# A change to a kernel

A Trainium2 kernel in raw Bass. Each change is traced through the code before it is run; then its result is given, and at the end why.

## The inputs

From the reference program:

~~~python
D_MODEL = 1024
BATCH = 1
SEQ = 512
DEPTH = 2
GRID_W = 64
CTX_LEN = 256
N_MIXERS = 2
N_SSD_LAYERS = (DEPTH + N_MIXERS - 1) // N_MIXERS
N_ATTN_LAYERS = DEPTH // N_MIXERS
EPS = 1e-6
SSD_EXPAND = 2
D_INNER = SSD_EXPAND * D_MODEL
SSD_HEADDIM = 64
SSD_HEADS = D_INNER // SSD_HEADDIM
SSD_GROUPS = 8
SSD_HPG = SSD_HEADS // SSD_GROUPS
D_STATE = 128
CONV_W = 5
SSD_CHUNK = 128
CONV_DIM = D_INNER + 2 * SSD_GROUPS * D_STATE
SSD_IN_DIM = 2 * D_INNER + 2 * SSD_GROUPS * D_STATE + 2 * SSD_HEADS
HEAD_DIM = 64
N_Q_HEADS = D_MODEL // HEAD_DIM
N_KV_HEADS = 4
Q_PER_KV = N_Q_HEADS // N_KV_HEADS
D_ATTN = N_Q_HEADS * HEAD_DIM
QKV_DIM = (N_Q_HEADS + 2 * N_KV_HEADS) * HEAD_DIM
ROPE_AXIS_DIM = HEAD_DIM // 2
ROPE_THETA = 10000.0
Q_BLOCK = 128
N_EXPERTS = 16
D_EXPERT = D_MODEL
EC_CAPACITY = 2
DEPTH_2 = 1
CHUNK = 64
N_MEM = 256
BRANCH_WIDTH = 512
N_BRANCH = 3
LRU_WIDTH = BRANCH_WIDTH
LRU_BLOCKS = 8
LRU_BLOCK = LRU_WIDTH // LRU_BLOCKS
CONV_WIDTH = 4
LRU_C = 8.0
def setup_inputs(seed=0):
    out = dict(first_inputs(seed))
    for name, value in second_inputs(seed + 1).items():
        if name != "x":
            out[name + "_2"] = value
    return out
def setup_inputs(seed=0):
    import zlib
    import numpy as np
    out = dict(_drawn_inputs(seed))
    spreads = {}
    factors = {'attn_q_norm_w': 8.0,
     'attn_k_norm_w': 8.0,
     'lru_b_a_2': 22.642,
     'lru_b_x_2': 8.0,
     'pool_scale_2': 4.909,
     'b_gate_2': 8.0,
     'g_mix_post_2': 3.454,
     'g_mem_pre_2': 4.44,
     'g_mem_kv_2': 2.959,
     'g_mem_post_2': 13.894,
     'g_ffn_pre_2': 11.422,
     'g_ffn_post_2': 22.021}
    for name, (base, spread) in spreads.items():
        noise = np.random.default_rng([zlib.crc32(name.encode()), seed]).standard_normal(out[name].shape)
        drawn = base * np.exp(spread * noise) if base else spread * noise
        out[name] = __import__('jax').numpy.asarray(drawn.astype(out[name].dtype))
    for name, factor in factors.items():
        out[name] = (out[name] * factor).astype(out[name].dtype)
    return out
~~~

## The kernel

This version passes the check below. Parts that the changes do not touch are left out, as marked.

~~~python
import itertools
from contextlib import ExitStack
import numpy as np
import concourse.bass as bass
from concourse import mybir
F32 = mybir.dt.float32
F32R = mybir.dt.float32r
BF16 = mybir.dt.bfloat16
ALU = mybir.AluOpType
ACT = mybir.ActivationFunctionType
AX = mybir.AxisListType
P = 128
D = 1024
KD = D // P
LAT, CTX = 512, 256
NL, NC = LAT // P, CTX // P
NT = NL + NC
TOK = LAT + CTX
# ... lines 19 to 32 left out
QH, KVH = 16, 4
# ... lines 34 to 48 left out
class Ring:
# ... lines 50 to 65 left out
    def take(self, marks):
        first, before = len(self.ends), self.marks
        for m in marks:
            self.marks += m
            self.ends.append([(self.done, self.marks)])
        return first, before
    def take_cut(self, chunks):
        before, blocks_before, out = self.marks, self.blocks_p, []
        self.done_ahead, self.ahead = self.ahead, 0
        for blocks in chunks:
            if isinstance(blocks, int):
                self.marks += blocks
                self.ends.append([(self.done, self.marks)])
                continue
            for ks, cols, marks in blocks:
                self.marks += marks
                self.blocks_p += 1
                out.append((len(self.ends), ks, cols, self.marks))
            self.ends.append([(self.low_p, self.blocks_p)])
# ... lines 85 to 156 left out
class Stage:
    def __init__(self, env, base):
        self.env = env
        self.at = base
# ... lines 161 to 172 left out
    def sbr(self, name, shape, dtype=F32R):
        self.at = -(-self.at // 8) * 8
        self.at += int(np.prod(shape[1:]))
        return carve_r(self.env, f"{name}_{self.env.stage}", self.at - int(np.prod(shape[1:])), shape, dtype)
    def sem(self, name):
        num = self.bank[self.n]
        self.n += 1
        return self.es.enter_context(self.env.nc.semaphore(f"{name}_{self.env.stage}", num))
# ... lines 181 to 198 left out
def carve_r(env, name, at, shape, dtype=F32R):
    size = int(np.prod(shape[1:]))
    assert at + size <= AREA and at % 8 == 0, (name, at, size)
    env.tiles += 1
    return env.nc.alloc_sbuf_tensor_at(f"{name}_{env.tiles}", shape, dtype, offset=env.area_at + 4 * at)[:]
# ... lines 204 to 215 left out
def setup(env):
    nc, ins = env.nc, env.ins
    with Stage(env, 0) as st:
# ... lines 219 to 224 left out
        at = 0
        for name, n in PARAM_ROWS:
# ... lines 227 to 229 left out
            while done < n:
                k = min(n - done, P - at % P)
                pieces.append((src[done:done + k, :], at // P, at % P, k))
# ... lines 233 to 289 left out
def col(env, name, i=0):
    a = env.col_at[name] + i
    return env.cols[:, a:a + 1]
class Modulate:
    def __init__(self, env, st, chunks, banks, keep=()):
        self.env, self.chunks, self.banks, self.keep = env, chunks, banks, keep
# ... lines 296 to 304 left out
    def end(self, i):
        self.env.ring_.ends.append([(self.env.mod_used, self.m0 + i + 1)])
# ... lines 307 to 323 left out
        env, bank = self.env, self.banks[0]
# ... lines 325 to 358 left out
        env, (layer, c) = self.env, self.chunks[i]
# ... lines 360 to 377 left out
class ModulateFours:
    def __init__(self, env, st, chunks, banks, keep=()):
        self.env, self.chunks, self.banks, self.keep = env, chunks, banks, keep
# ... lines 381 to 390 left out
    def end(self, i):
        self.env.ring_.ends.append([(self.env.mod_used, self.m0 + i + 1)])
# ... lines 393 to 411 left out
        env, bank = self.env, self.banks[0]
# ... lines 413 to 449 left out
        env = self.env
# ... lines 451 to 484 left out
        at = [mod.end(i) for i in range(mod.n)]
# ... lines 486 to 566 left out
def products(pe, out, x, y, start, stop):
    if not isinstance(x, tuple):
        return pe.matmul(out, x, y, start=start, stop=stop)
    for n, (a, b) in enumerate(((x[0], y[0]), (x[0], y[1]), (x[1], y[0]))):
        mm = pe.matmul(out, a, b, start=start and n == 0, stop=stop and n == 2)
    return mm
def norm_turn(env, base, src, hT, groups, width=D, token_out=None, load=None, keep=None, ssd=False, ahead=(), first=None, tiled=False):
    parts = isinstance(hT, tuple)
# ... lines 575 to 769 left out
def ssd_project(env, t, base):
# ... lines 771 to 773 left out
    with Stage(env, base) as st:
        tm = st.sb("token_major", [P, 2, TOK])
# ... lines 776 to 778 left out
        sx = st.sb("x_features", [P, 2, TOK])
# ... lines 780 to 794 left out
        first, at = len(ring.ends), []
        parts = [[(all_k, slice(0, 2 * H), 2)]] + [marked(HALF)] * nz + [[(all_k, slice(f * P, (f + 1) * P), 2) for f in range(4)]] * nx
        m0, b0, blocks = ring.marks, ring.blocks_p, []
        for n, chunk in enumerate(parts):
            blocks += ring.take_cut([chunk])[0]
            if n >= 1:
                at.append(mod.end(n - 1))
# ... lines 802 to 914 left out
        def _(act):
# ... lines 916 to 933 left out
            for f in range(ft):
# ... lines 935 to 947 left out
                act.activation(dst[:, LAT:TOK], cv[:, f % 2, LATP:LATP + CTX], ACT.Silu)
# ... lines 949 to 952 left out
        def _(dve):
# ... lines 954 to 970 left out
            def file(f):
# ... lines 972 to 976 left out
                dve.tensor_copy(tm[:, f % 2, HALF:TOK], ps[:, b + 1, 0:2 * P])
# ... lines 978 to 999 left out
def ssd_scan(env, t, base):
# ... lines 1001 to 1004 left out
    for d, order in ((0, (4, 5, 0, 1, 2, 3)), (1, (5, 4, 3, 2, 1, 0))):
        for i, c in enumerate(order):
            steps.append((d, i, c))
# ... lines 1008 to 1286 left out
def project_add(env, base, X, hT, kd, gate=None, norm=None, load=None, out=None, ahead=None):
    ps, ring = env.ps, env.ring_
    nk = -(-kd // KD)
    with Stage(env, base) as st:
# ... lines 1291 to 1300 left out
        pairs = kd // 2
        per = pairs - 1 + NL
        closed = lambda n, j: m0 + n * per + pairs + j
# ... lines 1304 to 1321 left out
        def _(pe):
            for m, (_, ks, cols, _) in enumerate(cuts):
                n, q = m // pairs, m % pairs
                pe.wait_ge(ring.low_p, b0 + m + 1)
                hi, lo = (ring.part(x, m, ks, cols) for x in (ring.hi, ring.lo))
                for j in range(NL):
                    for k in (2 * q, 2 * q + 1):
                        mm = products(pe, ps[:, 4 * n + j, :], tuple(x[:, k, j * P:(j + 1) * P] for x in hT),
                                      (hi[:, k % 2, :], lo[:, k % 2, :]), k == 0, k == kd - 1)
                    if q == pairs - 1 or j == NL - 1:
                        mm.then_inc(ring.done, 1)
        @block.scalar
        def _(act):
# ... lines 1335 to 1345 left out
            for n in range(2):
                for q in range(pairs):
# ... lines 1348 to 1391 left out
def project_add_turn(env, base, X, hT, kd, norm, parts, gain, ahead, keep=None, memory=None):
    ps, ring = env.ps, env.ring_
    with Stage(env, base) as st:
# ... lines 1395 to 1403 left out
        pairs = kd // 2
        per = pairs - 1 + NL
        chunks = [[(slice(k, k + 2), slice(0, HALF), NL if k + 2 == kd else 1) for k in range(0, kd, 2)] for _ in range(2)]
        if memory is not None:
            mh, kT, v, nm = memory
            chunks.append([(ALL_K, tile(f), 1) for f in range(4)])
            chunks.append([(slice(k, k + 2), slice(0, HALF), nm if k + 2 == KD else 1) for k in range(0, KD, 2)])
        cuts, m0, b0 = ring.take_cut(chunks)
        views = {cuts[0][0] + n: ring.view(cuts[0][0] + n, kd if n < 2 else KD, HALF) for n in range(len(chunks))}
        closed = lambda n, j: m0 + n * per + pairs + j
        main, ended = 2 * pairs, m0 + 2 * per
# ... lines 1415 to 1429 left out
        def _(pe):
            def cut_parts(m):
                pe.wait_ge(ring.low_p, b0 + m + 1)
                return tuple(ring.part(x, m, cuts[m][1], cuts[m][2]) for x in (ring.hi, ring.lo))
            def keys(f):
                w = cut_parts(main + f)
                pe.wait_ge(weighed, f // 2 + 1)
                for k in range(KD):
                    mm = products(pe, ps[:, f // 2, f % 2 * nm * P:(f % 2 + 1) * nm * P], tuple(x[:, k, :] for x in w),
                                  tuple(x[:, k, :] for x in mh), k == 0, k == KD - 1)
                mm.then_inc(ring.done, 1)
            def values(b):
                w = cut_parts(main + 4 + b)
                for t in range(nm):
                    if b == 0:
                        pe.wait_ge(weighed, t + 3)
                    for k in (2 * b, 2 * b + 1):
                        mm = products(pe, ps[:, 2 + t, :], tuple(x[:, k, t * P:(t + 1) * P] for x in mh),
                                      tuple(x[:, k % 2, :] for x in w), k == 0, k == KD - 1)
# ... lines 1449 to 1460 left out
            for m in range(main):
                n, q = m // pairs, m % pairs
                hi, lo = cut_parts(m)
                for j in range(NL):
                    for k in (2 * q, 2 * q + 1):
                        mm = products(pe, ps[:, 4 * n + j, :], tuple(x[:, k, j * P:(j + 1) * P] for x in hT),
                                      (hi[:, k % 2, :], lo[:, k % 2, :]), k == 0, k == kd - 1)
                    if q == pairs - 1 or j == NL - 1:
# ... lines 1469 to 1486 left out
        def _(act):
# ... lines 1488 to 1506 left out
            def keys_leave(b):
                act.wait_ge(ring.done, ended + 2 * b + 2)
                act.activation(flat(kT[:, 2 * b:2 * b + 2, :]), ps[:, b, :], ACT.Copy).then_inc(keys_out, 1)
            act.activation(junk[:, 0:1], env.ones[:, 0:1], ACT.Sqrt)
            m = ring.done_ahead
            for n in range(2):
                for q in range(pairs):
# ... lines 1514 to 1599 left out
def gate_out(env, base, y, rstd, parts, X, gates, load):
    ps, ring = env.ps, env.ring_
    order = list(reversed(range(NT)))
    kd, pairs = 2 * KD, KD
    per = pairs - 1 + NT
    with Stage(env, base) as st:
# ... lines 1606 to 1614 left out
        gain = lambda m, q: col(env, "ssd_norm_w", 2 * (m % pairs) + q)
# ... lines 1616 to 1635 left out
        def _(pe):
# ... lines 1637 to 1648 left out
            def product(m, i):
                _, ks, cols, _ = cuts[m]
                hi, lo = (ring.part(x, m, ks, cols) for x in (ring.hi, ring.lo))
                q = m % pairs
                for k in (2 * q, 2 * q + 1):
                    mm = products(pe, ps[:, i, :], tuple(x[:, k, :] for x in parts[i]), (hi[:, k % 2, :], lo[:, k % 2, :]),
# ... lines 1655 to 1668 left out
            for m in range(CUTS, 2 * pairs):
                n, q = m // pairs, m % pairs
                pe.wait_ge(ring.low_p, b0 + m + 1)
                for i in range(NT):
# ... lines 1673 to 1675 left out
                    if q == pairs - 1 or i == NT - 1:
                        mm.then_inc(ring.done, 1)
        @block.scalar
        def _(act):
# ... lines 1680 to 1701 left out
            for m in range(CUTS, 2 * pairs):
                cut(m)
        @block.vector
        def _(dve):
# ... lines 1706 to 1718 left out
            def leave(n):
                h = slice(n * HALF, (n + 1) * HALF)
                for i in range(NT):
                    dve.wait_ge(ring.done, m0 + n * per + pairs + i)
# ... lines 1723 to 1740 left out
            for m in range(CUTS, pairs + CUTS - 1):
# ... lines 1742 to 1745 left out
            for m in range(pairs + CUTS - 1, 2 * pairs):
# ... lines 1747 to 1950 left out
def experts_columns(env, layer, X, nt, stream):
# ... lines 1952 to 1956 left out
    with Stage(env, 0) as st:
# ... lines 1958 to 1971 left out
        used, read = st.sem("inputs_used"), st.sem("outputs_used")
        a_s, c_s, z_s = st.sem("latent_a_done"), st.sem("context_sums_done"), st.sem("context_rows_done")
# ... lines 1974 to 1980 left out
        def released(n):
            e, c = divmod(n, CHUNKS)
            return (used, 2 * e + c // 2 + 1) if c < 4 else (read, 2 * e + c - 3)
# ... lines 1984 to 2024 left out
        def _(pe):
# ... lines 2026 to 2035 left out
            def inputs(e, c):
# ... lines 2037 to 2055 left out
                else:
                    if ctx:
                        of_contexts().then_inc(c_s, 1)
                    of_latents(0).then_inc(a_s, 1)
                    mm = of_latents(1)
                mm.then_inc(used, 1)
            turn_gathered(0)
            for e in range(E):
# ... lines 2064 to 2078 left out
                pe.wait_ge(h_s, e + 1)
                for j in range(4):
                    tr = pe.transpose(ps[:, G, j * P:(j + 1) * P], h[:, j * P:(j + 1) * P], env.ident[:])
                tr.then_inc(t_s, 1)
                if e:
                    pe.wait_ge(y_s, e)
                    if ctx:
                        pe.wait_ge(yc_s, e)
                for c in range(2):
                    stream.wait(pe, CHUNKS * e + 4 + c)
                    w = stream.view(CHUNKS * e + 4 + c)
                    if ctx:
                        pe.wait_ge(hTc_s, e + 1)
                        for j in (0, 2):
                            mm = groups(Z, R, [hTc[:, j + q, c * R:(c + 1) * R] for q in range(2) for n in range(2)],
                                        [w[:, j + q, half(n)] for q in range(2) for n in range(2)], (c, j) == (0, 0), (c, j) == (1, 2))
                        if c == 1:
                            mm.then_inc(z_s, 1)
                    pe.wait_ge(hT_s, e + 1)
                    for j in range(4):
                        mm = groups(Y, L, [hT[:, j, c * L:(c + 1) * L]] * 2, [w[:, j, half(n)] for n in range(2)],
                                    (c, j) == (0, 0), (c, j) == (1, 3))
                    mm.then_inc(read, 1)
        @block.scalar
        def _(act):
            def gathered_out(e):
                act.wait_ge(turned, e + 1)
                for k in range(KD):
                    for u, (o, m) in enumerate(segs):
                        a = k % 4 * S + o
                        last = act.activation(xg[:, k * S + o:k * S + o + m], ps[:, T + k // 4, a:a + m], ACT.Identity,
                                              scale=env.modc[:, 3, u, k:k + 1], bias=env.modc[:, 2, u, k:k + 1])
                    if k % 4 == 3:
                        last.then_inc(x_s, 1)
            gathered_out(0)
            for e in range(E):
                if ctx:
                    act.wait_ge(c_s, e + 1)
                    act.activation(gc, ps[2 * R:4 * R, C, :], ACT.Copy)
                    act.activation(sc, ps[0:2 * R, C, :], ACT.Silu).then_inc(sc_s, 1)
                act.wait_ge(a_s, e + 1)
                act.activation(sa, ps[:, A, :], ACT.Silu).then_inc(sa_s, 1)
                act.wait_ge(t_s, e + 1)
                act.activation(flat(hT), ps[:, G, :], ACT.Copy).then_inc(hT_s, 1)
                if e + 1 < E:
                    gathered_out(e + 1)
                if ctx:
                    act.wait_ge(z_s, e + 1)
                    act.activation(odd, ps[2 * R:4 * R, Z, :], ACT.Copy).then_inc(odd_s, 1)
        @block.vector
        def _(dve):
            dve.wait_ge(g2_in, a1 * 2)
            for e in range(E):
                if ctx:
                    dve.wait_ge(sc_s, e + 1)
                    dve.tensor_tensor(sc, sc, gc, ALU.mult).then_inc(hc_s, 1)
                dve.wait_ge(sa_s, e + 1)
                dve.wait_ge(used, 2 * (e + 1))
                dve.tensor_tensor(h, ps[:, G, :], sa, ALU.mult).then_inc(h_s, 1)
                if ctx:
                    dve.wait_ge(tc_s, e + 1)
                    dve.tensor_copy(flat(hTc), ps[:, C, 0:8 * R]).then_inc(hTc_s, 1)
                if e >= 2:
                    dve.wait_ge(added, a0 + a1 * (e - 1))
                dve.wait_ge(read, 2 * e + 2)
                dve.scalar_tensor_tensor(y[e % 2], ps[:, Y, :], env.gates[:, e:e + 1], g2, ALU.mult, ALU.mult).then_inc(y_s, 1)
                if ctx:
                    dve.wait_ge(odd_s, e + 1)
                    dve.tensor_tensor(yc[e % 2], ps[0:2 * R, Z, :], odd, ALU.add)
                    dve.drain()
                    dve.scalar_tensor_tensor(yc[e % 2], yc[e % 2], env.gates_c[:, e:e + 1], g2c, ALU.mult, ALU.mult).then_inc(yc_s, 1)
def experts_combined(env, layer, X, stream):
    ps, ring = env.ps, env.ring_
    L = PICK[0]
    with Stage(env, NL * D) as st:
        xg = st.sb("gathered", [P, KD * L])
        rows_in = [st.sb(f"gathered_rows{i}", [L, D]) for i in range(2)]
        h, hT = st.sb("hidden", [P, HALF]), st.sb("hidden_turned", [P, 4, 2 * L])
        y, g2 = st.sb("pair_rows", [P, 2, HALF]), st.sb("row_gates", [P, HALF])
        tokens_, spread = st.sb("token_numbers", [P, LAT]), st.sb("gates_at_tokens", [P, LAT])
        assert st.at <= AREA - 6 * SLOT
        gathered, g0 = env.gathered, layer * 16 * (E // 2)
        turned, x_s = st.sem("gathered_turned"), st.sem("gathered_ready")
        used, read = st.sem("inputs_used"), st.sem("outputs_used")
        a_s, sa_s, h_s = st.sem("a_done"), st.sem("silu_done"), st.sem("hidden_done")
        t_s, hT_s, y_s = st.sem("hidden_turned"), st.sem("hidden_ready"), st.sem("rows_ready")
        numbered, spread_s, mixed, summed = st.sem("tokens_numbered"), st.sem("gates_spread"), st.sem("pair_mixed"), st.sem("rows_summed")
        g2_in, weight_in = st.sem("row_gates_in"), st.sem("norm_row_in")
        block = st.block()
        A, G, Y, T = 0, 1, 3, 5
        spare = (2, 4, 7)
        half = lambda n: slice(n * HALF, (n + 1) * HALF)
        def released(n):
            e, c = divmod(n, CHUNKS)
            return (used, 2 * e + c // 2 + 1) if c < 4 else (read, 2 * e + c - 3)
        stream.released = released
        @block.sync
        def _(sp):
            sp.wait_ge(gathered[0], g0 + 16)
            for n in range(2):
                cols = slice(5 * D + n * HALF, 5 * D + (n + 1) * HALF)
                sp.dma_start(g2[n * L:(n + 1) * L, :], env.mod_dram[layer, 0, cols].partition_broadcast(L)).then_inc(g2_in, 16)
            stream.load_to(sp, CHUNKS * E)
            sp.wait_ge(*released(CHUNKS * E - CHUNKS * E % len(stream.slots)))
            sp.dma_start(env.norm_row, env.ins["final_norm_w"].partition_broadcast(P)).then_inc(weight_in, 16)
            for n in range(CHUNKS * E - len(stream.slots), CHUNKS * E):
                if n % len(stream.slots) in stream.ring_at:
                    sp.wait_ge(*released(n))
            ring.limit = env.moe_at[layer + 1]
            ring.load_to(sp, len(ring.ends) + SLOTS)
            sp.wait_ge(weight_in, 16)
        @block.gpsimd
        def _(pool):
            for e in range(E):
                if e >= 2:
                    pool.wait_ge(turned, e - 1)
                where = bass.IndirectOffsetOnAxis(ap=env.picks[0:L, e:e + 1], axis=0)
                pool.indirect_dma_start(out=rows_in[e % 2], out_offset=None, in_=env.xn_dram[layer],
                                        in_offset=where).then_inc(gathered[e % 2], 16)
                if e == 1:
                    pool.iota(tokens_, pattern=[[1, LAT]], base=0, channel_multiplier=0,
                              allow_small_or_imprecise_dtypes=True).then_inc(numbered, 1)
        @block.tensor
        def _(pe):
            def groups(bank, x, ws, first, last):
                for i, w in enumerate(ws):
                    mm = pe.matmul(ps[i * L:(i + 1) * L, bank, :], x, w, start=first, stop=last, skip_group_check=True)
                return mm
            def turn_gathered(e):
                pe.wait_ge(gathered[e % 2], g0 + 16 * (e // 2 + 1))
                for k in range(KD):
                    tr = pe.transpose(ps[:, T + k // 4, k % 4 * L:(k % 4 + 1) * L], rows_in[e % 2][:, k * P:(k + 1) * P],
                                      env.ident[0:L, 0:L])
                tr.then_inc(turned, 1)
            def inputs(e, c):
                n = CHUNKS * e + 2 * c
                stream.wait(pe, n)
                stream.wait(pe, n + 1)
                for i, bank in enumerate((A, G)):
                    w = stream.view(n + i)
                    for k in range(4):
                        x = xg[:, (4 * c + k) * L:(4 * c + k + 1) * L]
                        mm = groups(bank, x, [w[:, k, half(q)] for q in range(2)], (c, k) == (0, 0), (c, k) == (1, 3))
                    if (c, i) == (1, 0):
                        mm.then_inc(a_s, 1)
                mm.then_inc(used, 1)
            def mix(p, ts):
                pe.wait_ge(spread_s, p + 1)
                pe.wait_ge(y_s, 2 * p + 2)
                for t in ts:
                    for n in range(2):
                        m = 8 * p + 2 * t + n
                        if m >= len(spare):
                            pe.wait_ge(summed, m - len(spare) + 1)
                        pe.matmul(ps[:, spare[m % len(spare)], :], spread[:, t * P:(t + 1) * P], y[:, n, :],
                                  start=True, stop=True).then_inc(mixed, 1)
            turn_gathered(0)
            for e in range(E):
                pe.wait_ge(x_s, 2 * e + 1)
                if e:
                    pe.wait_ge(hT_s, e)
                inputs(e, 0)
                pe.wait_ge(x_s, 2 * e + 2)
                if e and e % 2 == 0:
                    mix(e // 2 - 1, (0, 1))
                inputs(e, 1)
                if e and e % 2 == 0:
                    mix(e // 2 - 1, (2, 3))
                if e + 1 < E:
                    turn_gathered(e + 1)
                pe.wait_ge(h_s, e + 1)
                for j in range(4):
                    tr = pe.transpose(ps[:, G, j * P:(j + 1) * P], h[:, j * P:(j + 1) * P], env.ident[:])
                tr.then_inc(t_s, 1)
                if e:
                    pe.wait_ge(y_s, e)
                for c in range(2):
                    stream.wait(pe, CHUNKS * e + 4 + c)
                    w = stream.view(CHUNKS * e + 4 + c)
                    pe.wait_ge(hT_s, e + 1)
                    for j in range(4):
                        mm = groups(Y, hT[:, j, c * L:(c + 1) * L], [w[:, j, half(n)] for n in range(2)],
                                    (c, j) == (0, 0), (c, j) == (1, 3))
                    mm.then_inc(read, 1)
            mix(E // 2 - 1, range(NL))
        @block.scalar
        def _(act):
            def gathered_out(e):
                act.wait_ge(turned, e + 1)
                for k in range(KD):
                    last = act.activation(xg[:, k * L:(k + 1) * L], ps[:, T + k // 4, k % 4 * L:(k % 4 + 1) * L], ACT.Identity,
                                          scale=env.modc[:, 3, 0, k:k + 1], bias=env.modc[:, 2, 0, k:k + 1])
                    if k % 4 == 3:
                        last.then_inc(x_s, 1)
            gathered_out(0)
            for e in range(E):
                act.wait_ge(a_s, e + 1)
                act.activation(h, ps[:, A, :], ACT.Silu).then_inc(sa_s, 1)
                act.wait_ge(t_s, e + 1)
                act.activation(flat(hT), ps[:, G, :], ACT.Copy).then_inc(hT_s, 1)
                if e + 1 < E:
                    gathered_out(e + 1)
        @block.vector
        def _(dve):
            def add(p, ts):
                for t in ts:
                    for n in range(2):
                        dve.wait_ge(mixed, 8 * p + 2 * t + n + 1)
                        dve.tensor_tensor(X[:, t, half(n)], X[:, t, half(n)], ps[:, spare[(8 * p + 2 * t + n) % len(spare)], :],
                                          ALU.add).then_inc(summed, 1)
            dve.wait_ge(numbered, 1)
            dve.wait_ge(g2_in, 32)
            for e in range(E):
                p, r = e // 2, e % 2 * L
                if e and r == 0:
                    add(p - 1, (0, 1))
                dve.wait_ge(sa_s, e + 1)
                dve.wait_ge(used, 2 * (e + 1))
                dve.tensor_tensor(h, ps[:, G, :], h, ALU.mult).then_inc(h_s, 1)
                if e and r == 0:
                    add(p - 1, (2, 3))
                rows = slice(r, r + L)
                spot = dve.tensor_scalar(spread[rows, :], tokens_[rows, :], env.tokens[rows, e:e + 1], env.gates[rows, e:e + 1],
                                         ALU.is_equal, ALU.mult)
                if r:
                    spot.then_inc(spread_s, 1)
                dve.wait_ge(read, 2 * e + 2)
                for n in range(2):
# ... lines 2307 to 2328 left out
def project(env, base, jobs, mix=None):
# ... lines 2330 to 2437 left out
def features(h, cols, tok, copies):
    return ALL_K, cols, [(lambda k, w: (w, tuple(x[:, k, tok] for x in h)), cols.stop - cols.start, tok.stop - tok.start, copies)]
def tokens(h, cols, tiles):
    groups = [((lambda k, w, t=t: (tuple(x[:, k, t * P:(t + 1) * P] for x in h), w)), P, cols.stop - cols.start, copies)
# ... lines 2442 to 2448 left out
def attend_masked_pairs(env, base, q, k, v, mask, oT, scale):
    ps = env.ps
    n_units, n_pairs = 4 * NL, 4
    with Stage(env, base) as st:
# ... lines 2453 to 2526 left out
        def _(dve):
# ... lines 2528 to 2538 left out
            def scale_out(m):
# ... lines 2540 to 2543 left out
                dve.tensor_tensor(oT[:, m // 2, a:a + 2 * P], b[:, 0:2 * P], spread[:, m % 2, :], ALU.mult).then_inc(scaled, 1)
# ... lines 2545 to 2656 left out
def attend_pairs(env, base, pairs, keys, scale):
    ps = env.ps
    kt = keys // P
    n_units = NL * len(pairs)
    with Stage(env, base) as st:
# ... lines 2662 to 2685 left out
        def _(pe):
            def scores(n):
                qs, ks = pairs[n // NL][0:2]
# ... lines 2689 to 2709 left out
            def output(n):
                vs, m = pairs[n // NL][2], n // 2
# ... lines 2712 to 2717 left out
                for t in range(kt):
                    for r in range(2):
                        b = r * keys + t * P
                        pe.matmul(ps[rows[r], 6 + m % 2, a:a + P], vs[t], pT[:, n % 2, b:b + P], start=t == 0, stop=t == kt - 1,
# ... lines 2722 to 2737 left out
        def _(act):
# ... lines 2739 to 2750 left out
            def leave(m):
                act.wait_ge(scaled, m + 1)
                p, a = m // 2, m % 2 * 2 * P
                act.activation(pairs[p][3][0][:, a:a + 2 * P], whole[:, m % 2, :], ACT.Copy).then_inc(high, 1)
# ... lines 2755 to 2763 left out
        def _(dve):
# ... lines 2765 to 2787 left out
            def leave(m):
                dve.wait_ge(high, m + 1)
                p, a = m // 2, m % 2 * 2 * P
                hi, lo = (x[:, a:a + 2 * P] for x in pairs[p][3])
# ... lines 2792 to 2804 left out
def project_qkv(env, base, X, mc, q, kv, h, qT, kT):
    ps, ins, ring = env.ps, env.ins, env.ring_
    half = HD // 2
    ns, quarter = [NT * KVH, 32, 32], NL * half
    jobs = [(kv, 0, NT), (q, 0, NL), (q, HALF, NL)]
    with Stage(env, base) as st:
# ... lines 2811 to 2838 left out
        turns = [(kv, g, NT) for g in range(KVH)] + [(q, j, NL) for j in range(QH // 2)]
# ... lines 2840 to 2845 left out
        def evacuate(eng, n):
            dst = kT[:, turns[n][1], :] if turns[n][0] is kv else qT[:, turns[n][1], :]
# ... lines 2848 to 2874 left out
        def _(pe):
# ... lines 2876 to 2905 left out
            for t in range(NT):
                for b in range(4):
# ... lines 2908 to 2913 left out
                    for k in (2 * b, 2 * b + 1):
                        mm = products(pe, ps[:, t, :], tuple(x[:, k, t * P:(t + 1) * P] for x in h),
# ... lines 2916 to 2921 left out
            for j, (_, _, nt) in enumerate(jobs):
                if j == 0:
                    continue
                for b in range(4):
                    pe.wait_ge(ring.low_p, b0 + m + 1)
                    hi, lo = (ring.part(x, m, slice(2 * b, 2 * b + 2), slice(0, HALF)) for x in (ring.hi, ring.lo))
                    for t in range(nt):
# ... lines 2929 to 2931 left out
                        for k in (2 * b, 2 * b + 1):
                            mm = products(pe, ps[:, g % 6, :], tuple(x[:, k, t * P:(t + 1) * P] for x in h),
# ... lines 2934 to 3033 left out
        def _(dve):
# ... lines 3035 to 3091 left out
            k = kv[:, :, 0:KVH * HD]
            scale(0, k, NT, KVH, NT)
            for t in range(NL):
                rope(k, 1, KVH, t)
            for t in range(NL, NT):
                xt = k[:, t, :].rearrange("p (h e) -> p h e", e=HD)
                dve.tensor_tensor(xt, xt, wk.unsqueeze(1).broadcast_to([P, KVH, HD]), ALU.mult)
# ... lines 3099 to 3116 left out
class Gates:
    def __init__(self, env, st, h, chunks, banks, bufs, gs=None):
        ring = env.ring_
        self.env, self.h, self.chunks, self.banks, self.bufs = env, h, chunks, banks, bufs
# ... lines 3121 to 3133 left out
    def products(self, pe, u):
# ... lines 3135 to 3139 left out
        for k in range(KD):
            mm = products(pe, self.env.ps[:, self.banks[u % 2], :], (hi[:, k, :], lo[:, k, :]), tuple(x[:, k, :] for x in self.h),
# ... lines 3142 to 3239 left out
def index_masks(env, base, qi, ki, wi, mask, pooled, yT, r, h, chunks):
    ps = env.ps
    heads, chunk, top_k = 8, 64, 128
    with Stage(env, base) as st:
# ... lines 3244 to 3249 left out
        logit, relu, used = st.sem("logits"), st.sem("relu_done"), st.sem("relu_used")
# ... lines 3251 to 3280 left out
        def _(act):
            def relus(a, b):
                for n in range(a, b):
                    t = n // heads
                    act.wait_ge(logit, n + 1)
                    if n >= 4:
                        act.wait_ge(used, n - 3)
# ... lines 3288 to 3298 left out
        def _(dve):
            dve.tensor_scalar(w8, wi, heads ** -0.5, None, ALU.mult)
            n = 0
            for t in range(NL):
# ... lines 3303 to 3305 left out
                for h in range(heads):
                    dve.wait_ge(relu, n + 1)
                    if h == 0:
                        dve.tensor_scalar(s, r[:, n % 4, 0:keys], w8[:, t, h:h + 1], None, ALU.mult).then_inc(used, 1)
                    else:
                        dve.scalar_tensor_tensor(s, r[:, n % 4, 0:keys], w8[:, t, h:h + 1], s, ALU.mult, ALU.add).then_inc(used, 1)
# ... lines 3312 to 3329 left out
def merge(env, base, branches, acc, merged, memory):
    ps, ring = env.ps, env.ring_
    with Stage(env, base) as st:
        gs = st.sb("gates", [P, 2, 4, LAT])
        tmp = st.sb("gated", [P, 2, LAT])
        used = st.sem("ups_used")
# ... lines 3336 to 3347 left out
        def _(sp):
            for c in range(6):
                if c >= 2:
                    sp.wait_ge(used, 4 * (c - 1))
# ... lines 3352 to 3377 left out
        def _(pe):
# ... lines 3379 to 3384 left out
            for c in range(6):
# ... lines 3386 to 3388 left out
                if c == 3:
                    pe.wait_ge(used, 8)
                if c in (1, 3):
                    turn_memory(c // 2)
                for f in range(4):
                    if c in (1, 3) and f >= 2:
                        pe.wait_ge(mem_low, 4 * (c // 2) + f + 1)
                    if c >= 2:
                        pe.wait_ge(used, 4 * (c - 2) + f + 1)
# ... lines 3398 to 3401 left out
        def _(dve):
# ... lines 3403 to 3411 left out
            for c in range(6):
# ... lines 3413 to 3416 left out
                for f in range(4):
# ... lines 3418 to 3422 left out
                    dve.tensor_tensor(dst, gs[:, c % 2, f, :], ps[:, 4 * (c % 2) + f, :], ALU.mult).then_inc(used, 1)
# ... lines 3424 to 3432 left out
def ffn_hidden(env, base, h, a):
# ... lines 3434 to 3436 left out
    with Stage(env, base) as st:
        sg = st.sb("silu_gate", [P, 4, LAT])
        whole = st.sbr("hidden", [P, 2, LAT], F32)
        act_s, used = st.sem("silu_done"), st.sem("ups_used")
# ... lines 3441 to 3447 left out
        def _(pe):
            for c, m in enumerate(sizes):
                for part in range(2):
                    for f in range(m):
                        if c >= 1:
                            pe.wait_ge(*((act_s, 4 * (c - 1) + f + 1) if part == 0 else (used, 4 * (c - 1) + f + 1)))
# ... lines 3454 to 3456 left out
                        for k in range(KD):
                            mm = products(pe, ps[:, 4 * part + f, :], (hi[:, k, :], lo[:, k, :]), tuple(x[:, k, :] for x in h),
# ... lines 3459 to 3465 left out
        def _(act):
            n = ring.cut_after(act, cuts, views, ring.done_ahead, m0)
            for c, m in enumerate(sizes):
                for f in range(m):
                    act.wait_ge(ring.done, m0 + 8 * c + f + 1)
                    if c >= 1:
                        act.wait_ge(used, 4 * (c - 1) + f + 1)
# ... lines 3473 to 3477 left out
        def _(dve):
            for c, m in enumerate(sizes):
                for f in range(m):
# ... lines 3481 to 3483 left out
                    dve.tensor_tensor(w, sg[:, f, :], ps[:, 4 + f, :], ALU.mult).then_inc(used, 1)
# ... lines 3485 to 3488 left out
def build(nc, ins, out):
    env = Env()
    env.nc, env.ins, env.out, env.stage, env.col_at = nc, ins, out, 0, {}
    def dram(name, shape):
        return nc.dram_tensor(name, shape, F32).ap()
    env.mod_dram = dram("mod_rows_dram", (2, 2, 6 * D))
    env.gate_dram = dram("gate_dram", (24, P, LAT))
    env.rows_dram = dram("rows_dram", (NL, P, D))
    env.xn_dram = [dram(f"normed_rows{i}", (n, D)) for i, n in enumerate((TOK, LAT))]
    env.sum_dram = [dram(f"summed_rows{i}", (n, D)) for i, n in enumerate((TOK, LAT))]
    env.z_dram = dram("z_dram", (NT, P, DI))
    env.x_dram = dram("x_dram", (NT, P, DI))
    env.b_dram = dram("b_dram", (NT, P, G * NS))
    env.bt_dram = dram("bt_dram", (P, G, TOK))
    env.ct_dram = dram("ct_dram", (P, G, TOK))
    def kview(w, cols):
        return w[:, cols].rearrange("(k p) n -> p k n", p=P)
    with ExitStack() as es:
        sb = lambda name, shape: es.enter_context(nc.sbuf_tensor(name, shape, F32))
        env.tiles, env.area_at = 0, -(-nc.sbuf_base // 32) * 32
        env.area = sb("area", [P, AREA])
        env.ring = sb("ring", [P, SLOTS, SLOT])
        env.parts_at = -(-nc.sbuf_base // 32) * 32
        env.parts = sb("weight_parts", [P, 2, CUTS * CUT])
        env.hi = nc.alloc_sbuf_tensor_at("weights_high", [P, CUTS, CUT], F32R, offset=env.parts_at)
        env.lo = nc.alloc_sbuf_tensor_at("weights_low", [P, CUTS, CUT], F32R, offset=env.parts_at + 4 * CUTS * CUT)
        env.cols = sb("param_columns", [P, 3 * P])
        env.ident, env.ones, env.iota = sb("identity", [P, P]), sb("ones", [P, P]), sb("iota", [P, 16])
        env.picks = es.enter_context(nc.sbuf_tensor("picked_rows", [PICKS, E], mybir.dt.uint32))
        env.gates, env.gates_c = sb("picked_gates", [P, E]), sb("picked_context_gates", [2 * PICK[1], E])
        env.tokens = sb("picked_tokens", [P, E])
        env.spots = es.enter_context(nc.sbuf_tensor("picked_half_rows", [P, E], mybir.dt.uint32))
        env.spots_c = es.enter_context(nc.sbuf_tensor("picked_context_half_rows", [2 * PICK[1], E], mybir.dt.uint32))
        env.ident_b = es.enter_context(nc.sbuf_tensor("identity_bf16", [P, P], BF16))
        env.mask_b = es.enter_context(nc.sbuf_tensor("order_mask", [P, 2, P], BF16))
        env.tri = sb("triangles", [P, 4, P])
        env.cond, env.modc = sb("conditions", [P, KD, 2]), sb("modulation_columns", [P, 4, 2, KD])
        env.dtb, env.zero = sb("dt_bias", [P, 2 * H]), sb("zero", [P, 8])
        env.ps = es.enter_context(nc.psum_tensor("ps", [P, 8, HALF], F32))
        env.landed = [es.enter_context(nc.semaphore(f"slot{i}_landed")) for i in range(SLOTS)]
        env.marks = es.enter_context(nc.semaphore("matmul_marks"))
        env.mod_used, env.mods = es.enter_context(nc.semaphore("mod_chunks_used")), 0
        env.x0_in = es.enter_context(nc.semaphore("first_rows_in"))
        env.cut_sems = [es.enter_context(nc.semaphore(n)) for n in ("low_parts_by_pool", "high_parts_by_marks")]
        env.streamed = [[es.enter_context(nc.semaphore(f"layer{n}_chunk{i}_landed")) for i in range(SLOTS + 2 + 6)] for n in range(2)]
        env.gathered = [es.enter_context(nc.semaphore(f"{n}_rows_gathered")) for n in ("even", "odd")]
        env.added = es.enter_context(nc.semaphore("expert_rows_added"))
        banks = []
        for b in range(2):
            held = ExitStack()
            nums = [held.enter_context(nc.semaphore(f"bank{b}_{i}")).num for i in range(32)]
            banks.append((held, nums))
        env.sem_banks = [nums for _, nums in banks]
        for held, _ in banks:
            held.close()
        chunks = []
        halves = lambda w, a, b: [kview(w, slice(c, min(c + HALF, b))) for c in range(a, b, HALF)]
        ada = [halves(ins["ada_w"][i], 0, 6 * D) for i in range(2)]
        chunks += [ada[0][c] for c in (0, 2, 1, 3)]
        w = ins["ssd_in_w"][0]
        nx = DI + 2 * G * NS
        between = ada[0][4:] + ada[1][:4]
        chunks += halves(w, DI + nx, DI + nx + 2 * H)
        for n, chunk in enumerate(halves(w, 0, DI) + halves(w, DI, DI + nx)):
            chunks += [chunk] + between[n:n + 1]
        w = ins["ssd_out_w"][0]
        for n in range(2):
            for c in range(2):
                chunks.append(kview(w[c * D:(c + 1) * D, :], slice(n * HALF, (n + 1) * HALF)))
        moe_at = [len(chunks)]
        qkv = halves(ins["attn_qkv_w"][0], 0, 1536)
        chunks += [qkv[2], qkv[0]] + ada[1][4:6] + [qkv[1]] + ada[1][6:] + halves(ins["attn_out_w"][0], 0, D)
        moe_at.append(len(chunks))
        w = ins["w_in_2"][0]
        chunks += halves(w, 0, 2048) + halves(w, 2048, 2176) + halves(w, 2176, 2688) + halves(w, 2688, 2760)
        for c in range(6):
            a = 2760 + c % 3 * D + c // 3 * HALF
            chunks += halves(w, a, a + HALF)
        for c in range(6):
            chunks += halves(ins["w_branch_2"][0, c % 3], c // 3 * HALF, (c // 3 + 1) * HALF)
        chunks += halves(ins["w_out_2"][0], 0, D)
        chunks += halves(ins["w_mem_kv_2"][0], 0, D) + halves(ins["w_mem_q_2"][0], 0, HALF) + halves(ins["w_mem_o_2"][0], 0, D)
        w = ins["w_ffn_in_2"][0]
        for a in range(0, FF, HALF):
            b = min(a + HALF, FF)
            chunks += halves(w, a, b) + halves(w, FF + a, FF + b)
        w = ins["w_ffn_out_2"][0]
        for n in range(2):
            for a in range(0, FF, D):
                chunks.append(kview(w[a:min(a + D, FF), :], slice(n * HALF, (n + 1) * HALF)))
        moe_at.append(len(chunks))
        env.ring_, env.moe_at = Ring(env, chunks), moe_at
        env.ring_.limit = moe_at[0]
        X = carve(env, 0, [P, NT, D])
        env.norm_row = carve(env, AREA - SLOT, [P, D])
        mc = lambda q, u: (lambda k: env.modc[:, q, u, k:k + 1])
        t = Env()
        t.dt, t.a = carve(env, 0, [P, NT, 2 * H]), carve(env, NT * 2 * H, [P, NT, 2 * H])
        base = 2 * NT * 2 * H
        t.hh, t.hl = (carve_r(env, "h_parts", base + n * KD * TOK, [P, KD, TOK]) for n in range(2))
        xin = [(i, ins["x"][0, i * P:(i + 1) * P, :]) for i in range(NL)]
        xin += [(NL + i, ins["ctx"][0, i * P:(i + 1) * P, :]) for i in range(NC)]
        b1 = base + 2 * KD * TOK
        env.x0, env.xin = carve(env, b1, [P, NT, D]), [src for _, src in xin]
        setup(env)
        prologue(env, b1 + NT * D, (t.hh, t.hl))
        ssd_project(env, t, b1)
        t.y = carve(env, base, [P, NT, DI])
        ssd_scan(env, t, base + NT * DI)
        md = env.mod_dram
        spot = lambda i: NT * D + 4 * D * {5: 2, 4: 3, 3: 4, 2: 1, 1: 0, 0: 5}[i]
        yT = [tuple(carve_r(env, "y_parts", spot(i) + n * DI, [P, 2 * KD, P]) for n in range(2)) for i in range(NT)]
        top, rstd = NT * D + NT * 2 * DI, carve(env, AREA - 8, [P, NT])
        gate_out(env, top, t.y, rstd, yT, X, [md[0, 0, 2 * D:3 * D], md[0, 1, 2 * D:3 * D]], xin)
        moe(env, 0, X, NT, expert_stream(env, 0))
        q, kv = carve(env, NL * D, [P, NL, D]), carve(env, 2 * NL * D, [P, NT, HALF])
        at = 2 * NL * D + NT * HALF
        hp = tuple(carve_r(env, "h_parts", at + n * KD * TOK, [P, KD, TOK]) for n in range(2))
        half = slice(0, HALF)
        qT, kT = carve(env, at, [P, QH // 2, LAT]), carve(env, at + QH // 2 * LAT, [P, KVH, TOK])
        top = AREA - 3 * SLOT - KD * LAT
        assert top >= at + QH // 2 * LAT + KVH * TOK
        project_qkv(env, at + 2 * KD * TOK, X, mc, q, kv, hp, qT, kT)
        oT = carve_r(env, "outputs_high", NL * D, [P, KD, LAT]), carve_r(env, "outputs_low", top, [P, KD, LAT])
        pairs, halves_ = [], [slice(r * HD, (r + 1) * HD) for r in range(2)]
        for p in range(QH // 2):
            g = 2 * p // (QH // KVH)
            vs = [kv[:, t_, KVH * HD + g * HD:KVH * HD + (g + 1) * HD] for t_ in range(NT)]
            pairs.append(([qT[b, p, :] for b in halves_], [kT[b, g, :] for b in halves_], vs, tuple(x[:, p, :] for x in oT)))
        attend_pairs(env, top + KD * LAT, pairs, TOK, HD ** -0.5)
        stream = expert_stream(env, 1)
        project_add(env, 2 * NL * D, X, oT, KD, gate=env.mod_dram[1, 0, 2 * D:3 * D], ahead=lambda sp: stream.load_to(sp, SLOTS + 2))
        moe(env, 1, X, NL, stream)
        NLD = NL * D
        hp = tuple(carve_r(env, "h_parts", (1 + n) * NLD, [P, KD, LAT]) for n in range(2))
        norm_turn(env, 3 * NLD, X, hp, [(0, NL, lambda k: col(env, "g_mix_pre_2", k), None)],
                  ahead=[(ALL_K, tile(f)) for f in range(2)], first=env.norm_row, tiled=True)
        spent = at = 3 * NLD
        part, place = {}, {}
        for name, shape in (("lx", [P, 4, PAD3 + LAT]), ("gate", [P, 4, LAT]), ("pool", [P, 4, PAD15 + LAT]), ("q", [P, 4, LAT]),
                            ("qi", [P, 4, LAT]), ("k", [P, LAT]), ("ki", [P, LAT]), ("v", [P, NL, HD]), ("wi", [P, NL, 8]),
                            ("ya", [P, 4, LAT]), ("yb", [P, 4, LAT]), ("yc", [P, 4, LAT])):
            part[name], place[name] = carve(env, at, shape), at
            at += int(np.prod(shape[1:]))
        all_ = slice(0, LAT)
        def wide(name, pad, func=ACT.Copy):
            def copies(f):
                dst = part[name][:, f, pad:pad + LAT]
                def go(act, s):
                    if pad:
                        act.activation(part[name][:, f, 0:pad], s[:, 0:pad], ACT.Copy, scale=0.0)
                    return act.activation(dst, s, func)
                return go
            return (KD, HALF, [features(hp, tile(f), all_, copies(f)) for f in range(4)])
        vT = carve(env, AREA - LAT, [P, LAT])
        def twice(dst, rows, left):
            def copies(act, s):
                act.activation(dst[0:HD, :], s[0:HD, :], ACT.Copy)
                act.activation(dst[HD:P, :], s[0:HD, :], ACT.Copy)
                return act.activation(left, s[HD:HD + rows, :], ACT.Copy)
            return features(hp, slice(0, HD + rows), all_, copies)
        jobs = [wide("lx", PAD3), wide("gate", 0, ACT.Gelu_apprx_tanh), wide("pool", PAD15), wide("q", 0)]
        jobs.append((KD, 2 * HD, [twice(part["k"], HD, vT[HD:P, :])]))
        jobs.append(wide("qi", 0))
        jobs.append((KD, HD + 8, [twice(part["ki"], 8, vT[0:8, :])]))
        mix = Env()
        mix.wg, mix.ua = carve(env, place["yb"], [P, 2, 4 * P]), carve(env, place["yb"] + 8 * P, [P, 4, LAT])
        mix.lx, mix.pool, mix.softplus = part["lx"], part["pool"], carve(env, AREA - LAT - 8, [P, 4])
        scratch = place["yb"] + 8 * P + 4 * LAT
        project(env, scratch, jobs, mix)
        recurrence(env, scratch, mix.wg, mix.ua, mix.softplus, part["gate"], part["ya"], hp, (0, 1), vT, part["v"], part["wi"])
        mask = carve_r(env, "mask", spent, [P, NL, LAT], BF16)
        index_masks(env, place["yc"], part["qi"], part["ki"], part["wi"], mask, part["pool"], part["yb"], part["gate"], hp,
                    (2, 3, 4, 5))
        attend_masked_pairs(env, place["yc"] + 4 * LAT, part["q"], part["k"], part["v"], mask, part["yc"], HD ** -0.5)
        mT = tuple(carve_r(env, "merged_parts", spent + n * NLD, [P, KD, LAT]) for n in range(2))
        NM = 2
        mem_parts_at = -(-(place["yc"] + 4 * LAT) // 8) * 8
        mh = tuple(carve_r(env, "memory_parts", mem_parts_at + n * NM * D, [P, KD, NM * P]) for n in range(2))
        mem_at = NLD + 4 * LAT * 2 + 2 * LAT + 8
        merge(env, NLD, [part["ya"], part["yb"], part["yc"]], carve(env, spent + 2 * NLD, [P, 4, LAT]), mT,
              (carve(env, mem_at, [P, NM, D]), mh, carve(env, mem_at + NM * D, [P, D]),
               [ins["mem_2"][0, i * P:(i + 1) * P, :] for i in range(NM)]))
        at = 3 * NLD
        qT, kT, v = carve(env, at, [P, 4, LAT]), carve(env, at + 4 * LAT, [P, 4, NM * P]), carve(env, at + 6 * LAT, [P, NM, LAT])
        oT = tuple(carve_r(env, "outputs_parts", at + (8 + 4 * n) * LAT, [P, 4, LAT]) for n in range(2))
        at += 16 * LAT
        project_add_turn(env, 5 * NLD, X, mT, KD, ins["g_mix_post_2"][0], hp, lambda k: col(env, "g_mem_pre_2", k),
                         [(ALL_K, tile(f)) for f in range(2)], memory=(mh, kT, v, NM))
        project(env, at, [(KD, HALF, [features(hp, tile(f), all_, copy_to(qT[:, f, :])) for f in range(4)])])
        heads = [(qT[:, h, :], kT[:, h, :], [v[:, m, h * P:(h + 1) * P] for m in range(NM)], tuple(x[:, h, :] for x in oT)) for h in range(4)]
        attend_heads(env, at, heads, NM * P, P ** -0.5, P)
        project_add_turn(env, at, X, oT, 4, ins["g_mem_post_2"][0], hp, lambda k: col(env, "g_ffn_pre_2", k),
                         [(ALL_K, tile(f)) for f in range(2)], keep=env.rows_dram)
        ah = tuple(carve_r(env, "hidden_parts", 3 * NLD + n * FF // P * LAT, [P, FF // P, LAT]) for n in range(2))
        ffn_hidden(env, 0, hp, ah)
        project_add(env, NLD, X, ah, FF // P, norm=ins["g_ffn_post_2"][0],
                    load=[(i, env.rows_dram[i, :, :]) for i in range(NL)], out=out[0])
_INS = ["x", "c", "ctx", "c_ctx", "ada_w", "ada_b", "norm1_w", "norm2_w", "ssd_in_w", "ssd_conv_w", "ssd_conv_b",
        "ssd_dt_bias", "ssd_A_log", "ssd_D", "ssd_norm_w", "ssd_out_w", "attn_qkv_w", "attn_q_norm_w",
        "attn_k_norm_w", "attn_out_w", "moe_router_w", "moe_w1", "moe_w3", "moe_w2", "final_norm_w", "mem_2",
        "g_mix_pre_2", "w_in_2", "conv_w_2", "conv_b_2", "lru_w_a_2", "lru_b_a_2", "lru_w_x_2", "lru_b_x_2",
        "lru_a_param_2", "w_pool_2", "pool_scale_2", "w_branch_2", "b_gate_2", "w_out_2", "g_mix_post_2",
        "g_mem_pre_2", "g_mem_kv_2", "w_mem_q_2", "w_mem_kv_2", "w_mem_o_2", "g_mem_post_2", "g_ffn_pre_2",
        "w_ffn_in_2", "w_ffn_out_2", "g_ffn_post_2", "rope_cos", "rope_sin"]
def rope_tables():
    row = np.repeat(np.arange(LAT // 64), 64).astype(np.float32)
    column = np.tile(np.arange(64), LAT // 64).astype(np.float32)
    freq = np.float32(10000.0) ** (-np.arange(0, 32, 2, dtype=np.float32) / np.float32(32))
    ang = np.concatenate([row[:, None] * freq, column[:, None] * freq], axis=-1)
    return {"rope_cos": np.cos(ang).astype(np.float32), "rope_sin": np.sin(ang).astype(np.float32)}
_NAMES = _INS[:-2]
# ... lines 3701 to 3715 left out
~~~

## The check

Each version is built for the chip and then run in the instruction-level simulator with its race detector on. The run must end, and the outputs must be finite and agree with the reference within bounds. A version can fail by a data race, a semaphore race, a deadlock, NaN or inf, wrong values, a read of memory that it has not written, or a refusal by the build. The simulator fills memory that was never written with NaN and refuses most reads of bytes that still belong to an earlier tile.

## Change 1, to the kernel above

~~~diff
--- before.py
+++ after.py
@@ -3610,11 +3610,12 @@
         assert top >= at + QH // 2 * LAT + KVH * TOK
         project_qkv(env, at + 2 * KD * TOK, X, mc, q, kv, hp, qT, kT)
         oT = carve_r(env, "outputs_high", NL * D, [P, KD, LAT]), carve_r(env, "outputs_low", top, [P, KD, LAT])
+        qR, kR = carve_r(env, 'qr', at, [P, QH // 2, LAT]), carve_r(env, 'kr', at + QH // 2 * LAT, [P, KVH, TOK])
         pairs, halves_ = [], [slice(r * HD, (r + 1) * HD) for r in range(2)]
         for p in range(QH // 2):
             g = 2 * p // (QH // KVH)
             vs = [kv[:, t_, KVH * HD + g * HD:KVH * HD + (g + 1) * HD] for t_ in range(NT)]
-            pairs.append(([qT[b, p, :] for b in halves_], [kT[b, g, :] for b in halves_], vs, tuple(x[:, p, :] for x in oT)))
+            pairs.append(([qR[b, p, :] for b in halves_], [kR[b, g, :] for b in halves_], vs, tuple(x[:, p, :] for x in oT)))
         attend_pairs(env, top + KD * LAT, pairs, TOK, HD ** -0.5)
         stream = expert_stream(env, 1)
         project_add(env, 2 * NL * D, X, oT, KD, gate=env.mod_dram[1, 0, 2 * D:3 * D], ahead=lambda sp: stream.load_to(sp, SLOTS + 2))
~~~

### Trace

1. The diff has two edits, in one hunk.
 - Added: `qR, kR = carve_r(env, 'qr', at, ...), carve_r(env, 'kr', at + QH // 2 * LAT, ...)`. These are two F32R tensors, [P, 8, 512] and [P, 4, 768], inside the area.
 - Altered: the `pairs` entries take `qR[b, p, :]` and `kR[b, g, :]` in place of the `qT` and `kT` slices. They are read in `scores(n)` of `attend_pairs`. No bank, semaphore or loop count changes.

2. Are the new addresses legal and equal to the old ones? `at = 2 * NL * D + NT * HALF` is 8192 + 3072 = 11264, and 11264 % 8 is 0. The key offset is 11264 + 4096 = 15360, also a multiple of 8. The keys end at 15360 + 3072 = 18432. The existing `assert top >= at + QH // 2 * LAT + KVH * TOK` bounds the same end below `AREA`, so the assertion inside `carve_r` holds. No SBUF grows, because `alloc_sbuf_tensor_at` places a name over existing bytes.

3. Who writes those bytes before the first read? `evacuate` picks `kT[:, turns[n][1], :]` or `qT[:, turns[n][1], :]`. `turns` has four key groups (g = 0..3) and eight query groups (j = 0..7). First trip: g = 0 fills kT group 0, floats 15360 to 16127. A middle trip, j = 3, fills floats 12800 to 13311. Last, j = 7 fills 14848 to 15359. Every chunk of both views gets a writer, under the F32 names. Names do not change the bytes, and F32R is four bytes wide like F32, so bytes that are never written are not exposed.

4. Could a new race appear because the write is under `qT` and the read under `qR`? The kernel is raw, so order comes from semaphores and the stage boundary, not from names. `project_qkv` is called to its end before `attend_pairs`, and the read bytes are unchanged. The stage exit lines are left out, but the change does not touch them. No new access in time is made.

5. Do later tenants of the region matter? The outputs `oT` start at `NL * D` = 4096 and end at 8192, below 11264. The low part starts at `top`, at or above 18432. Neither overlaps the aliases, and `project_add` runs after them. This closes by the numbers.

6. Are the operands legal for TensorE? Both sides of a score product become F32R, so no mixing of F32 and F32R arises. Slices start at partition 0 or 64, with K = 64, as before. Pair 0 uses g = 0, pair 3 uses g = 6 // 4 = 1, pair 7 uses g = 14 // 4 = 3; all are in range. The values `vs` and `pT` keep their types. Whether the builder demands that an F32R operand was rounded by its producer is not shown; here the producers write F32 names. The refusal stays possible but unproved.

7. What happens to the numbers? The kernel's own F32R matmuls never take a plain value: `products` forms x0·y0, x0·y1 and x1·y0 from a high and a low part, three products that would be pointless if one F32R product kept full F32. The attention operands were F32, not split. With the change, each score is a single F32R product of unsplit data, with no low-part correction.

8. Is that loss small enough? The inputs multiply `attn_q_norm_w` and `attn_k_norm_w` by 8 each. Taking base weights near 1, which is an assumption, normalized elements are near 8, a 64-term dot product has a spread near 64·8 = 512, and `HD ** -0.5` brings it to about 64. If F32R keeps roughly 12 mantissa bits, a logit error is around 64·2^-12, or 0.01 to 0.02. The exponential turns that into a per-weight error of one or two percent. The Trainium skill does not give the width of F32R.

9. Does anything amplify it? The attention result enters `X`, then `moe(env, 1, X, NL, stream)` picks tokens per expert, and later `index_masks` selects with `top_k = 128`. Both are discrete choices: a near tie that flips replaces an entire row or key rather than shifting a value slightly.

10. Weighing: addresses, ordering and initialisation close by steps 2 to 5. The only standing effect that the printed lines support is reduced precision in logits with a large spread, feeding routing. The likely outcome is finite values that leave the bounds, with a rounding refusal by the build second, and a pass if the bounds are loose or F32R loses little.

Verdict before the run: it gives wrong values (chance of passing: 14 in 100).

### Result

The version read memory that it had not written, or went out of bounds.

~~~text
RuntimeError: Attempt to read data for sbuf tensor qr_21_13477 (id: 49) accessed memory that's potentially conflicting with
  - area (line 3507, 
~~~

## Trying a fix

The message says that a read of `qr_21_13477`, the query alias, touched bytes conflicting with `area`; it is cut after line 3507. `qT` and `kT` are carves of `area`, which likely means views of that one tensor. `project_qkv` receives them, and `evacuate` takes its `dst` from them, so the bytes from float 11264 to 18432 belong to `area`. The added line lays separate F32R tensors over those bytes with `alloc_sbuf_tensor_at`, and nothing ever writes through them; the altered `pairs` line makes `scores` read them. Step 3's claim that names do not matter fails here. `kR` has the same fault behind the query read. A repair can let the producer write through the tensors that are read. Passing `qR` and `kR` to `project_qkv` does so without an extra copy or space, and also makes the write an F32R one.

~~~diff
--- before.py
+++ after.py
@@ -3606,10 +3606,9 @@
         hp = tuple(carve_r(env, "h_parts", at + n * KD * TOK, [P, KD, TOK]) for n in range(2))
         half = slice(0, HALF)
-        qT, kT = carve(env, at, [P, QH // 2, LAT]), carve(env, at + QH // 2 * LAT, [P, KVH, TOK])
+        qR, kR = carve_r(env, 'qr', at, [P, QH // 2, LAT]), carve_r(env, 'kr', at + QH // 2 * LAT, [P, KVH, TOK])
         top = AREA - 3 * SLOT - KD * LAT
         assert top >= at + QH // 2 * LAT + KVH * TOK
-        project_qkv(env, at + 2 * KD * TOK, X, mc, q, kv, hp, qT, kT)
+        project_qkv(env, at + 2 * KD * TOK, X, mc, q, kv, hp, qR, kR)
         oT = carve_r(env, "outputs_high", NL * D, [P, KD, LAT]), carve_r(env, "outputs_low", top, [P, KD, LAT])
-        qR, kR = carve_r(env, 'qr', at, [P, QH // 2, LAT]), carve_r(env, 'kr', at + QH // 2 * LAT, [P, KVH, TOK])
         pairs, halves_ = [], [slice(r * HD, (r + 1) * HD) for r in range(2)]
         for p in range(QH // 2):
~~~

The four key groups and eight query groups are now written and read through the same two tensors, so the ownership refusal should go. Addresses, sizes, semaphores and instruction counts stay the same. The left-out body of `evacuate` likely only copies into `dst`, which may be F32R. The main risk is the one that the refusal hid: unsplit F32R scores with large logits may move the later routing and leave the bounds, so a pass is less likely than not. Chance of passing: 40 in 100.

The patched version passed the check.

The pass confirms that writing through `qR` and `kR` ends the refusal, and that unsplit F32R scores stay within the bounds, against the forecast's odds; the patched version was not run on a chip. It cures the fault that the check reported, keeps the whole change and adds no order. Against the failing version no address and no order differs, so what it mends is the simulator's refusal; the writes now also go to F32R tensors. What `carve` returns and what `evacuate` does with `dst` are guesses at left-out lines, which the run fits. No other printed place shows the slip.

## Why change 1 failed

The check's own text decides the case: most reads of bytes that still belong to an earlier tensor are refused under another one, even at equal addresses. Before the change, `evacuate` wrote and `attend_pairs` read through the same `qT` and `kT`, so writer and reader agreed. The refusal is the simulator's: with addresses, bytes and order as before, a chip would be expected to read the values just written (not run).

The trace in hindsight. Step 3 went wrong. It asked who writes the bytes, found that all writers use `qT` and `kT`, and assumed that the simulator follows addresses alone. Step 4's "order comes from semaphores and the stage boundary, not from names" holds for races but does not settle ownership. Step 10 then wrongly counted initialisation as closed "by steps 2 to 5" and left this refusal out of its list of outcomes.

The printed `carve_r` calls `alloc_sbuf_tensor_at`, a separate tensor, and the high part of `oT`, made the same way, is written through its own name in `leave` (`pairs[p][3][0][:, a:a + 2 * P]`) before its use. `qR` had no such write.

Step 7's claim that F32R matmuls "never take a plain value" goes beyond the printed lines: `products` also has an `if not isinstance(x, tuple)` branch for plain operands, and the types of all the plain operands in the kernel are not printed. Steps 7 to 9 put their weight on precision, which the failing run never reached. The patched version did reach it, with F32R scores and no low parts, and passed, so the loss that step 10 called likely to leave the bounds does not do so in this check.

To carry over. When a change reads existing bytes through a newly allocated overlapping tensor, check that some instruction writes them under that new name first; for most reads, matching addresses and ordering do not satisfy this simulator.
